# A change to a kernel

A Trainium2 kernel in Tile. Each change is traced through the code before it is run; then its result is given, and at the end why.

## The inputs

From the reference program:

~~~python
D_MODEL = 1024
BATCH = 1
SEQ = 1024
DEPTH = 1
DEC_BATCH = 8
DEC_SEQ = 8
PAST_LEN = 8192
PAGE_SIZE = 128
EPS = 1e-6
POOL_WINDOWS = (2, 4, 8, 16)
N_POOL_GROUPS = len(POOL_WINDOWS)
D_POOL = D_MODEL // 2
POOL_GROUP = D_POOL // N_POOL_GROUPS
POOL_BUF = max(POOL_WINDOWS) - 1
SSM_EXPAND = 2
D_INNER = SSM_EXPAND * D_MODEL
HEAD_DIM = 64
N_HEADS = D_INNER // HEAD_DIM
N_BC_GROUPS = 4
HEADS_PER_GROUP = N_HEADS // N_BC_GROUPS
D_STATE = 128
CONV_W = 4
D_XBC = D_INNER + 2 * N_BC_GROUPS * D_STATE
CHUNK = 128
N_BRANCH = 2
SPLITS = (D_POOL, 2 * D_POOL, 2 * D_POOL + D_INNER, 2 * D_POOL + D_INNER + D_XBC,
          2 * D_POOL + D_INNER + D_XBC + N_HEADS)
IN_COLS = 2 * D_POOL + D_INNER + D_XBC + N_HEADS + N_BRANCH * D_MODEL
kernel_name = "pool_ssd_gated_hybrid_step"
_drawn_inputs = setup_inputs
def setup_inputs(seed: int = 0) -> dict:
    key = jax.random.key(seed)
    ks = jax.random.split(key, 24)
    nrm = lambda k, shape, s: jax.random.normal(k, shape, jnp.float32) * s
    dt0 = jnp.exp(jax.random.uniform(ks[13], (DEPTH, N_HEADS), jnp.float32, np.log(1e-3), np.log(1e-1)))
    return {
        "x_prompt": nrm(ks[0], (BATCH, SEQ, D_MODEL), 1.0),
        "x_sample": nrm(ks[1], (DEC_BATCH, DEC_SEQ, D_MODEL), 1.0),
        "state_pool": nrm(ks[2], (DEPTH, DEC_BATCH, POOL_BUF, D_POOL), 1.0),
        "state_conv": nrm(ks[3], (DEPTH, DEC_BATCH, CONV_W - 1, D_XBC), 1.0),
        "state_ssm": nrm(ks[4], (DEPTH, DEC_BATCH, N_HEADS, HEAD_DIM, D_STATE), 0.5),
        "c_prompt": nrm(ks[5], (BATCH, D_MODEL), 1.0),
        "c_sample": nrm(ks[6], (DEC_BATCH, D_MODEL), 1.0),
        "w_ada": nrm(ks[7], (DEPTH, D_MODEL, 3 * D_MODEL), 0.5 * D_MODEL ** -0.5),
        "b_ada": nrm(ks[8], (DEPTH, 3 * D_MODEL), 0.02),
        "norm_g": 1.0 + nrm(ks[9], (DEPTH, D_MODEL), 0.05),
        "w_in": nrm(ks[10], (DEPTH, D_MODEL, IN_COLS), D_MODEL ** -0.5),
        "conv_w": nrm(ks[11], (DEPTH, CONV_W, D_XBC), CONV_W ** -0.5),
        "conv_b": nrm(ks[12], (DEPTH, D_XBC), 0.02),
        "dt_bias": dt0 + jnp.log(-jnp.expm1(-dt0)),
        "a_log": jnp.log(jax.random.uniform(ks[14], (DEPTH, N_HEADS), jnp.float32, 1.0, 16.0)),
        "d_skip": 1.0 + nrm(ks[15], (DEPTH, N_HEADS), 0.1),
        "ssm_norm_g": 1.0 + nrm(ks[16], (DEPTH, D_INNER), 0.05),
        "pool_w": nrm(ks[17], (DEPTH, N_POOL_GROUPS, POOL_GROUP, POOL_GROUP), POOL_GROUP ** -0.5),
        "pool_scale": 1.0 + nrm(ks[18], (DEPTH, D_POOL), 0.1),
        "w_pool_out": nrm(ks[19], (DEPTH, D_POOL, D_MODEL), D_POOL ** -0.5),
        "w_ssm_out": nrm(ks[20], (DEPTH, D_INNER, D_MODEL), D_INNER ** -0.5),
        "w_o": nrm(ks[21], (DEPTH, D_MODEL, D_MODEL), D_MODEL ** -0.5),
        "final_g": 1.0 + nrm(ks[22], (D_MODEL,), 0.05),
    }
def setup_inputs(seed=0):
    import zlib
    import numpy as np
    out = dict(_drawn_inputs(seed))
    spreads = {}
    factors = {'d_skip': 8.0, 'ssm_norm_g': 7.011, 'pool_scale': 5.987}
    for name, (base, spread) in spreads.items():
        noise = np.random.default_rng([zlib.crc32(name.encode()), seed]).standard_normal(out[name].shape)
        drawn = base * np.exp(spread * noise) if base else spread * noise
        out[name] = __import__('jax').numpy.asarray(drawn.astype(out[name].dtype))
    for name, factor in factors.items():
        out[name] = (out[name] * factor).astype(out[name].dtype)
    return out
~~~

## The kernel

This version passes the check below. Parts that the changes do not touch are left out, as marked.

~~~python
from contextlib import ExitStack
import concourse.bass as bass
import concourse.tile as tile
from concourse import mybir
from concourse.masks import make_identity
from concourse._compat import with_exitstack
F32 = mybir.dt.float32
F32R = mybir.dt.float32r
AF = mybir.ActivationFunctionType
ALU = mybir.AluOpType
PSUM = bass.MemoryType.PSUM
DRAM = bass.MemoryType.DRAM
# ... lines 13 to 15 left out
RAW = 3
TCKW = dict(schedule_with_timeline_sim=True)
P = 128
D = 1024
KT = D // P
SEQ = 1024
NB = 8
NS = 64
T = SEQ + NS
DI = 2048
NH = 32
# ... lines 27 to 37 left out
HF, SB = T // 2, T // 4
FAR = 1e30
@with_exitstack
def tile_pool_ssd_step(
    ctx: ExitStack, tc: tile.TileContext,
    x_prompt, x_sample, state_pool, state_conv, state_ssm, c_prompt, c_sample,
    w_ada, b_ada, norm_g, w_in, conv_w, conv_b, dt_bias, a_log, d_skip, ssm_norm_g,
    pool_w, pool_scale, w_pool_out, w_ssm_out, w_o, final_g,
    y_prompt, y_sample, new_pool_p, new_conv_p, new_ssm_p, new_pool_s, new_conv_s, new_ssm_s,
):
    nc = tc.nc
    uid = [0]
    def nm(s):
        uid[0] += 1
        return f"{s}_{uid[0]}"
# ... lines 53 to 59 left out
    def open_(name, bufs, side="left"):
        cm = tc.tile_pool(name=name, bufs=bufs, side=side, reuse_waits="tile")
        kept.append(cm)
# ... lines 63 to 67 left out
    hs = open_("hs", 3)
    pa = open_("pa", 1)
    right = tc.tile_pool(name="tf", bufs=1, side="right", reuse_waits="tile")
    tfp = right.__enter__()
    def G(shape=(P, T), dt=F32):
        return hp.tile(list(shape), dt, tag="G", name=nm("G"), bufs=8)
    def R(shape=(P, T), dt=F32):
        return hs.tile(list(shape), dt, tag="R", name=nm("R"), bufs=3)
    def Y4(pool, dt=F32R):
        return pool.tile([P, 4, T], dt, tag="Y", name=nm("Y"), bufs=2)
    def PB():
        return psB.tile([P, 512], F32, tag="ps", name=nm("ps"))
    def PA():
        return psA.tile([P, 512], F32, tag="mm", name=nm("mm"))
    def const(shape, name, dt=F32):
        return cp.tile(shape, dt, tag=name, name=name)
    load = nc.sync.dma_start
    store_ = nc.scalar.dma_start
    mm = nc.tensor.matmul
    act = nc.scalar.activation
    V = nc.vector
    ident = const([P, P], "ident")
    make_identity(nc, ident)
    blk = const([NS, NB], "blk")
    nc.gpsimd.memset(blk, 1.0)
    nc.gpsimd.affine_select(blk, blk, [[-8, NB]], ALU.is_ge, 0.0, base=0, channel_multiplier=1)
    nc.gpsimd.affine_select(blk, blk, [[8, NB]], ALU.is_ge, 0.0, base=7, channel_multiplier=-1)
    ones = const([P, P], "ones")
    nc.gpsimd.memset(ones, 1.0)
    eps = const([P, 1], "eps")
    nc.gpsimd.memset(eps, EPS)
    rc = const([P, 15], "rc")
    for t in range(15):
        nc.gpsimd.memset(rc[:, t:t + 1], 1.0 / (t + 1))
# ... lines 102 to 114 stand in the diff
    pscl = vT[:, 40:44]
    def c_turn():
        act(c9, c9, AF.Silu)
        ps = PB()
        for k in range(KT):
            nc.tensor.transpose(ps[:, k * 9:k * 9 + 9], c9[:, k * P:(k + 1) * P], ident[:9, :9])
        V.tensor_copy(scT[:, :, 0:9], ps[:, :72].rearrange("p (k b) -> p k b", b=9))
    def v_turn():
        ps = PB()
        nc.tensor.transpose(ps[:, :44], vb, ident[:44, :44])
        V.tensor_copy(vT, ps[:, :44])
        V.tensor_scalar(vT[:, 8:16], vT[:, 8:16], 1.0, None, ALU.add)
    def split(raw, kept=None, ncols=P, eng=None):
        hi = wp.tile([P, 4, P], F32R, tag="whi", name=nm("whi"), bufs=4)
        lo = wp.tile([P, 4, P], F32R, tag="wlo", name=nm("wlo"), bufs=4)
        ins = act(hi[:, :, :ncols], raw[:, :, :ncols], AF.Copy)
        if kept is not None:
            kept.append(ins.ins)
        (eng or nc.gpsimd).tensor_tensor(lo[:, :, :ncols], raw[:, :, :ncols], hi[:, :, :ncols].bitcast(F32), ALU.subtract)
        return hi, lo
    def raw_(shape=(P, 4, P)):
        return pa.tile(list(shape), F32, tag="raw", name=nm("raw"), bufs=RAW)
    def prep(src, nk):
        out = []
        with tc.high_priority(PRI):
            for k0 in range(0, nk, 4):
                raw = raw_()
                load(raw, src[k0 * P:(k0 + 4) * P, :].rearrange("(k p) c -> p k c", p=P))
                out.append(split(raw))
        return out
    def wcols(c0):
        return lambda: prep(w_in[0, :, c0:c0 + P], KT)
    xr = []
    xbig = [Y4(hs, F32), Y4(hs, F32)]
    ss = const([P, 9], "ss")
    rs = const([P, 9], "rs")
    hh_ = [None] * KT
    hl_ = [None] * KT
    def x_load(i):
        n = P if i < 8 else NS
        xt = R([P, D]) if i == 8 else xbig[i // 4][:, i % 4, :D]
        load(xt[:n], x_prompt[0, i * P:(i + 1) * P, :] if i < 8 else x_sample.rearrange("b t d -> (b t) d"))
        xr.append((xt, n))
    def x_square(i, eng):
        xt, n = xr[i]
        sqj = pa.tile([P, D], F32, tag="rawA", name=nm("sqj"), bufs=3)
        if eng is V:
            V.scalar_tensor_tensor(sqj[:n], xt[:n], 1.0, xt[:n], ALU.mult, ALU.mult, accum_out=ss[:n, i:i + 1])
        else:
            act(sqj[:n], xt[:n], AF.Square, accum_out=ss[:n, i:i + 1])
    def x_root(a, b):
        n = xr[a][1]
        act(rs[:n, a:b], ss[:n, a:b], AF.Sqrt, bias=eps[:n], scale=1.0 / D)
    def x_unit(a, b):
# ... lines 169 to 175 stand in the diff
            tf[k] = tfp.tile([P, T], F32, tag="tf", name=nm("tf"), bufs=8)
        px = PB()
        c = 0
        for i in range((0, *XG)[g3], XG[g3]):
            xt, n = xr[i]
            nc.tensor.transpose(px[:, c:c + n], xt[:n, k * P:(k + 1) * P], ident[:n, :n])
            c += n
        o = BLK[g3][0]
        if eng is not V and k % 2:
            act(tf[k][:, o:o + c], px[:, :c], AF.Copy)
        else:
            V.tensor_copy(tf[k][:, o:o + c], px[:, :c])
    pm, wraw = [None] * 2, {}
    wbig = [Y4(hp, F32), Y4(hp, F32)]
    md = const([P, 16, 9], "md")
    def ada_load(part, k):
        w = wbig[k // 4][:, k % 4, :D] if part == 0 else G((P, D))
        wraw[part, k] = w.rearrange("p (s c) -> p s c", s=2)
        load(wraw[part, k], w_ada[0, k * P:(k + 1) * P, 0:2 * D].rearrange("p (s h c) -> p s h c", s=2, h=2)[:, :, part])
    def ada_mm(part, k):
        if k == 0:
            pm[part] = PB()
        for j in range(4):
            mm(pm[part][32 * j:32 * j + 32, :256], scT[:, k, :], wraw[part, k][:, j // 2, j % 2 * 256:j % 2 * 256 + 256],
               start=(k == 0), stop=(k == KT - 1))
    def ada_end(part):
        mr = pa.tile([P, 256], F32, tag="rawA", name=nm("mr"), bufs=3)
        act(mr, pm[part][:, :256], AF.Copy)
        ps = PB()
        for i in range(2):
            nc.tensor.transpose(ps[:, i * P:(i + 1) * P], mr[:, i * P:(i + 1) * P], ident)
        pv = ps[:, :256].rearrange("p (i j b) -> p j i b", i=2, j=4)
        for s in (1, 0):
            m4 = slice(8 * s + 4 * part, 8 * s + 4 * part + 4)
# ... lines 210 to 219 left out
    def h_make(g3, ks):
# ... lines 221 to 224 left out
        for k in ks:
# ... lines 226 to 236 left out
            if e < w:
                ts_ = t[:, e:w].rearrange("p (b i) -> p b i", i=8)
                V.tensor_tensor(ts_, ts_, sc[:, 1:9].unsqueeze(2).to_broadcast([P, NB, 8]), ALU.mult)
                V.tensor_tensor(ts_, ts_, sh[:, 1:9].unsqueeze(2).to_broadcast([P, NB, 8]), ALU.add)
                act(hi, t, AF.Copy)
# ... lines 242 to 244 left out
    line = [0, {}]
# ... lines 246 to 253 left out
        line[0] = len(traced)
    def gemm(w, rh, rl, nk, done, blocks=GB):
        for _ in gemm_(w, rh, rl, nk, done, blocks):
            pass
    def gemm_(w, rh, rl, nk, done, blocks=GB):
        for o, n in blocks:
            ps = PA()
            for k in range(nk):
                hi, lo = w[k // 4]
                a, b = hi[:, k % 4, :], lo[:, k % 4, :]
                mm(ps[:, :n], a, rh[k][:, o:o + n], start=(k == 0), stop=False)
                mm(ps[:, :n], a, rl[k][:, o:o + n], start=False, stop=False)
                mm(ps[:, :n], b, rh[k][:, o:o + n], start=False, stop=(k == nk - 1))
            with tc.high_priority(PRI):
                done(o, n, ps)
            yield
    dtb = const([P, 2], "dtb")
    Dv = const([P, 16], "Dv")
    cvT = pa.tile([P, 120], F32, tag="cvT", name="cvT")
    def late_loads():
# ... lines 274 to 277 left out
        load(dtb[0:NH, 0:1], dt_bias[0].rearrange("(h o) -> h o", o=1))
# ... lines 279 to 283 left out
        ps = PB()
        nc.tensor.transpose(ps[:, :120], va, ident[:120, :120])
        nc.tensor.transpose(ps[:, 120:136], dx.rearrange("m h r -> m (h r)"), ident[:16, :16])
        V.tensor_copy(cvT, ps[:, :120])
        V.tensor_copy(Dv, ps[:, 120:136])
    def dram(name, shape, dt=F32):
        return dr.tile(list(shape), dt, tag=name, name=name)
    acs_d, E_d, dts_d = dram("acs_d", [9, NH, P]), dram("E_d", [NH, NS]), dram("dts_d", [P, T])
    yp_d = dram("yp", [P, 4, T])
    gs_d = [dram(f"gs{m}", [P, T]) for m in range(8)]
    gp_d = [dram(f"gp{m}", [P, T]) for m in range(8)]
    m1_d = [dram(f"m1{m}", [P, T]) for m in range(8)]
    z_d = [dram(f"z{g}", [P, 4, T]) for g in range(NG)]
    xbc_d = [dram(f"xbc{g}", [P, 6, T]) for g in range(NG)]
    ys_d = [dram(f"ys{g}", [P, 4, NS]) for g in range(NG)]
    wp_d = [dram(f"wp{m}", [P, 2, 4, P]) for m in range(8)]
    ws_d = [[dram(f"ws{g}{m}", [P, 2, 4, P]) for m in range(8)] for g in range(NG)]
    def behind(engine, n=0):
        of = (i for i in reversed(nc.cur_bb.bb.instructions) if i.engine == engine)
# ... lines 303 to 305 left out
    def splits():
# ... lines 307 to 312 left out
        def begin(n):
            raws[n] = gas[0].tile([P, 4, P], F32, tag="pw", name=nm("pw"), bufs=2)
            with tc.issue_after(paced()):
                store_(raws[n], jobs[n][0].rearrange("(k p) c -> p k c", p=P))
        def halve(n):
            raw, gain = raws[n], jobs[n][1]
            hi = gas[0].tile([P, 4, P], F32R, tag="ph", name=nm("ph"), bufs=1)
            with tc.issue_after(paced()):
                if gain is not None:
                    for k in range(4):
                        act(raw[:, k], raw[:, k], AF.Copy, scale=vT[:, gain + k:gain + k + 1])
                act(hi, raw, AF.Copy)
                store_(jobs[n][2][:, 0], hi.bitcast(F32))
            nc.gpsimd.tensor_tensor(raw.bitcast(F32R), raw, hi.bitcast(F32), ALU.subtract)
# ... lines 327 to 329 left out
        at = {}
        for n in range(len(jobs)):
            for f, step in ((end, 5), (begin, 0), (halve, 3)):
                at.setdefault(n * 17 // 5 + step, []).append((f, n))
# ... lines 334 to 340 left out
    def ready(d):
        def ws():
            with tc.high_priority(PRI):
                hi, lo = wtiles()
                load(hi.bitcast(F32), d[:, 0])
                load(lo.bitcast(F32), d[:, 1])
            return [(hi, lo)]
        return ws
    S2, S1, S3 = [None] * 4, [None] * 4, [None] * 4
    def a_part(i, j):
        sl = lambda s: slice(HF * i + SB * s, HF * i + SB * s + SB)
# ... lines 352 to 354 left out
    def s4_part(k, s):
        sl = slice(HF + SB * s, HF + SB * s + SB)
        return hh_[k][:, sl], hl_[k][:, sl]
    def combine():
        L_, R_ = slice(0, HF), slice(HF, T)
        big = []
        def parts(src, hi, lo):
            act(hi, src, AF.Copy)
            V.tensor_tensor(lo, src, hi.bitcast(F32), ALU.subtract)
        def room(lst, k):
            if lst is S1:
                lst[k] = (hs.tile([P, 2, HF], F32R, tag="sq", name="S1", bufs=1) if k == 3 else R((P, 2, HF), F32R))
            else:
                if k == 0:
                    big.append(Y4(hs).rearrange("p k (j n) -> p k j n", j=2))
# ... lines 370 to 375 left out
        for k in range(4):
# ... lines 377 to 381 left out
            act(S2[k][:, 0], a[:, L_], AF.Copy)
# ... lines 383 to 402 left out
    def pair_w(c0, c1, pri, early):
        def run():
            with tc.high_priority(pri):
                raws = []
                for j in range(2):
                    r = pa.tile([P, 4, 2, P], F32, tag="rawA", name=nm("rawA"), bufs=3)
# ... lines 409 to 411 left out
                    else:
                        for t, c in enumerate((c0, c1)):
                            load(r[:, :, t], rows_[:, c:c + P].rearrange("(k p) c -> p k c", p=P))
                    raws.append(r)
            b11, b12, b21, b22 = raws[0][:, :, 0], raws[0][:, :, 1], raws[1][:, :, 0], raws[1][:, :, 1]
            w = []
            def add(x):
                with tc.high_priority(pri):
                    w.append(split(x, highs, eng=V if early else None))
            def diff(dst, x, y, op=ALU.subtract, eng=V):
                with tc.high_priority(pri):
# ... lines 423 to 432 stand in the diff
                add(t2)
                yield
                add(t3)
                yield
                diff(b12, b12, b11)
                add(b12)
                yield
                add(b22)
                yield
            def steps():
                t3, t2 = raw_(), raw_()
                diff(t3, b22, b12)
                yield
                diff(t2, t3, b11, ALU.add)
                add(t2)
                add(t3)
                yield
                diff(b12, b12, b11)
                add(b12)
                add(b21)
                diff(t2, t2, b21, eng=nc.gpsimd)
                add(t2)
                add(b22)
# ... lines 456 to 458 left out
            add(b11)
            prep_q.append(steps())
            return w, prep_q[-1]
        return run
    prep_q = []
    turn = [0]
    def product(w, A, use):
        for s in range(2):
            turn[0] ^= 1
            p = (PA if turn[0] else PB)()[:, :SB]
            for k in range(4):
                hi, lo = w[0][:, k], w[1][:, k]
                ah, al = A(k, s)
                mm(p, hi, ah, start=(k == 0), stop=False)
                mm(p, hi, al, start=False, stop=False)
                mm(p, lo, ah, start=False, stop=(k == 3))
            with tc.high_priority(PRI):
                use(s, p)
    def strassen(w, d0, d1, early=False):
        def tmp(tag):
            return pa.tile([P, 2, SB], F32, tag=tag, name=nm(tag))
# ... lines 480 to 487 left out
        def fourth(s, p):
            out(d1, HF, u3, c2)(s, p)
            add(u2, u2)(s, p)
        s1, u2, u3, c2 = tmp("s1"), tmp("u2"), tmp("u3"), tmp("c2")
        if early:
            def fifth(s, p):
                out(d0, HF, s1, u3, ALU.subtract)(s, u3[:, s])
                out(d1, HF, s1, c2)(s, p)
                add(u2, u2)(s, p)
            product(w[0], a_part(0, 0), lambda s, p: act(s1[:, s], p, AF.Copy))
            yield
            product(w[1], a_part(0, 1), out(d0, 0, s1, c2))
            yield
            product(w[2], a_part(1, 1), lambda s, p: act(u3[:, s], p, AF.Copy))
# ... lines 502 to 510 left out
        product(w[0], a_part(0, 0), lambda s, p: act(s1[:, s], p, AF.Copy))
# ... lines 512 to 523 left out
    def pair(c0, c1, f0, f1, pri=PRI, early=False):
# ... lines 525 to 531 left out
        def run(w):
            w, prep = w
            prep_q.remove(prep)
            for _ in prep:
                pass
            its = [f0, f1]
            for n, _ in enumerate(strassen(w, *[next(it) for it in its])):
                between(n)
                yield
            between(6)
            yield
            for it in its:
                next(it, None)
            later.extend(its)
        get_w = pair_w(c0, c1, pri, early)
        def ws():
            w = get_w()
            for it in (f0, f1):
                next(it)
            return w
        return (ws, opening if early else run)
# ... lines 553 to 561 left out
                step()
            if n in (3, 4, 5) and prep_q:
                next(prep_q[0], None)
            while n == 6 and later:
                step()
    def to_dram(func, dst):
        yield
        def done(o, n, comb, buf):
            s = (o % HF) // SB
            comb(buf[:, s])
            act(buf[:, s], buf[:, s], func)
            if s:
# ... lines 574 to 580 stand in the diff
        o, n = BLK[i]
        ps = PA()
        for kk in range(2):
            for part in (hh_, hl_):
                for r in range(4):
                    k = 4 * kk + r
                    mm(ps[32 * r:32 * r + 32, :n], w[:, k, :], part[k][:, o:o + n].bitcast(F32),
                       start=(kk == 0 and part is hh_), stop=(kk == 1 and part is hl_))
        s = pa.tile([P, HF], F32, tag=("s1", "u2", "u3")[i], name=nm("dts"))
        act(s[:, :n], ps[:, :n], AF.Identity, bias=dtb[:, 0:1])
        store_(dts_d[:, o:o + n], s[:, :n])
    gas = []
    CW_ = SEQ + 3 + 11 * NB
    def GA(shape):
        return gas[0].tile(list(shape), F32, tag="GA", name=nm("GA"), bufs=7)
# ... lines 596 to 598 left out
    def u_unit(gi):
# ... lines 600 to 605 left out
        up = GA([P, CW_])
        us = small([P, NB, 23], "us", 1)
        def done(o, n, comb, buf):
            e = min(o + n, SEQ) - o
            comb(up[:, 15 + o:15 + o + e], 0, e)
            if e < n:
                comb(us[:, :, 15:23], e, n, lambda t: t.rearrange("p (b t) -> p b t", t=8))
        yield done
        V.memset(up[:, 0:15], 0.0)
        ps = PB()
        nc.tensor.transpose(ps[:, :120], stp, ident[:120, :120])
        V.tensor_copy(us[:, :, 0:15], ps[:, :120].rearrange("p (b t) -> p b t", t=15))
        u64 = sm.tile([P, NB, 8], F32, tag="rsm", name=nm("u64"))
        act(u64, us[:, :, 15:23], AF.Copy)
        u15 = sm.tile([P, 27], F32, tag="t27", name=nm("u15"))
        act(u15[:, 0:15], up[:, SEQ:SEQ + 15], AF.Copy)
        yield
        a, av = up, us
        ab = [GA([P, T]) for _ in range(2)]
        for l in range(L):
# ... lines 626 to 628 left out
            bv = small([P, NB, 23], "bv", 2)
# ... lines 630 to 638 left out
        V.tensor_tensor(e[:, :wn - 1], a[:, 15:15 + wn - 1], rc[:, :wn - 1], ALU.mult)
# ... lines 640 to 644 left out
        ps = PB()
        nc.tensor.transpose(ps[:15, :P], u15[:, 0:15], ident)
        nc.tensor.transpose(ps[:NS, P:2 * P], u64.rearrange("p b t -> p (b t)"), ident)
        o15, o64 = [sm.tile([n, P], F32, tag="o27", name=nm("o15")) for n in (15, NS)]
        act(o15, ps[:15, :P], AF.Copy)
        act(o64, ps[:NS, P:2 * P], AF.Copy)
        store_(new_pool_p[0, 0, :, gi * P:(gi + 1) * P], o15)
        store_(new_pool_s[0, :, 7:15, gi * P:(gi + 1) * P], o64)
        y = up[:, :T]
        for o, n in BLK:
            ps = PB()
            mm(ps[:, :n], pwt, d[:, o:o + n], start=True, stop=True)
            act(y[:, o:o + n], ps[:, :n], AF.Copy, scale=pscl[:, gi:gi + 1])
        yp_[gi] = y
        yield 1
    def zp_unit(gi):
        yield
        sz = GA([P, T])
        def done(o, n, comb, buf):
            comb(sz[:, o:o + n])
            act(sz[:, o:o + n], sz[:, o:o + n], AF.Silu)
        yield done
        yield
# ... lines 668 to 673 stand in the diff
        in_line(every, True)
        raws = {}
        def w_load(t, j):
            raws[t, j] = raw_()
            c = C_G + D + t * P
            load(raws[t, j], w_in[0, j * 512:(j + 1) * 512, c:c + P].rearrange("(k p) c -> p k c", p=P))
        w = {}
        def w_split(t, j, eng=None):
            w[t, j] = split(raws[t, j], eng=eng)
        banks = {}
        def products(bi, ks):
            o, n = BLK[bi]
            for t in range(2):
                if (bi, t) not in banks:
                    banks[bi, t] = (PB if (bi, t) in ((1, 1), (2, 0), (2, 1)) else PA)()[:, :n]
            for k in ks:
                for t in range(2):
                    ps = banks[bi, t]
# ... lines 692 to 694 left out
                    mm(ps, a, rh, start=(k == 0), stop=False)
                    mm(ps, b, rh, start=False, stop=False)
                    mm(ps, a, rl, start=False, stop=(k == KT - 1))
        tags = iter(("s1", "u2", "u3", "c2", "s1", "u2"))
        def done(bi, t):
            o, n = BLK[bi]
            buf = pa.tile([P, HF], F32, tag=next(tags), name=nm("g0"))
            act(buf[:, :n], banks[bi, t], AF.Sigmoid)
            store_(gs_d[t][:, o:o + n], buf[:, :n])
        for i in range(9):
            x_load(i)
        for k in range(KT):
            if k == KT - 2:
                w_load(0, 0)
                w_load(1, 0)
            ada_load(0, k)
        for k in range(KT):
            if k == 2:
                w_load(0, 1)
                w_load(1, 1)
            ada_load(1, k)
        late = late_loads()
# ... lines 717 to 722 stand in the diff
        x_square(3, None)
        x_root(2, 4)
        for k in range(4):
            x_turn(0, k, V)
        x_unit(2, 4)
        x_square(4, None)
        x_root(4, 5)
        for k in range(4, 8):
# ... lines 731 to 741 stand in the diff
        for k in range(4, 8):
# ... lines 743 to 764 stand in the diff
        ada_mm(1, 1)
        w_split(0, 1, V)
        w_split(1, 1, V)
        products(1, range(4))
        h_make(2, range(4))
# ... lines 770 to 795 stand in the diff
                next(wst)
            if n < 5:
                next(sums)
        run(wz, hook)
        in_line(every)
    def conv_unit(mc, dst):
        stc = sm.tile([24, P], F32, tag="stc", name=nm("stc"), bufs=4)
        load(stc, state_conv[0, :, :, mc * P:(mc + 1) * P].rearrange("b t c -> (b t) c"))
        yield
        rp = GA([P, CW_])
        seg = rp[:, SEQ + 3:CW_].rearrange("p (b t) -> p b t", t=11)
        V.memset(rp[:, 0:3], 0.0)
        ps = PB()
        nc.tensor.transpose(ps[:, :24], stc, ident[:24, :24])
        act(seg[:, :, 0:3], ps[:, :24].rearrange("p (b t) -> p b t", t=3), AF.Copy)
        def done(o, n, comb, buf):
            e = min(o + n, SEQ) - o
            comb(rp[:, 3 + o:3 + o + e], 0, e)
            if e < n:
                comb(seg[:, :, 3:11], e, n, lambda t: t.rearrange("p (b t) -> p b t", t=8))
        yield done
        t27 = sm.tile([P, 27], F32, tag="t27", name=nm("t27"))
        act(t27[:, 0:24].rearrange("p (s t) -> p s t", t=3),
            rp[:, SEQ:SEQ + 88].rearrange("p (s t) -> p s t", t=11)[:, :, 0:3], AF.Copy)
        act(t27[:, 24:27], rp[:, SEQ + 88:SEQ + 91], AF.Copy)
        n = CW_ - 3
        d = GA([P, CW_])
# ... lines 823 to 827 left out
            if k < 3:
                yield 1
        s64 = sm.tile([P, NB, 8], F32, tag="rsm", name=nm("s64"))
        act(d[:, :SEQ], d[:, :SEQ], AF.Silu)
        act(s64, d[:, SEQ + 3:CW_].rearrange("p (b t) -> p b t", t=11)[:, :, 0:8], AF.Silu)
        store_(dst[:, :SEQ], d[:, :SEQ])
        store_(dst[:, SEQ:], s64.rearrange("p b t -> p (b t)"))
        ps = PB()
        nc.tensor.transpose(ps[:27, :P], t27, ident)
        o27 = sm.tile([27, P], F32, tag="o27", name=nm("o27"))
        act(o27, ps[:27, :P], AF.Copy)
# ... lines 839 to 874 stand in the diff
        nc.gpsimd.affine_select(mask, mask, [[1, P]], ALU.is_ge, 0.0, base=0, channel_multiplier=-1)
        nc.gpsimd.memset(maskS, 1.0)
        nc.gpsimd.affine_select(maskS, maskS, [[8, NB], [1, 8]], ALU.is_ge, 0.0, base=0, channel_multiplier=-1)
        nc.gpsimd.affine_select(maskS, maskS, [[-8, NB], [0, 8]], ALU.is_ge, 0.0, base=0, channel_multiplier=1)
        nc.gpsimd.tensor_copy(blkS.rearrange("p (b i) -> p b i", i=8), blk.unsqueeze(2).to_broadcast([NS, NB, 8]))
        for rr in range(3):
            nc.gpsimd.tensor_copy(blk3[32 * rr:32 * rr + 32], blk[:32, 0:4])
        F = 9 * NH
        s0 = sp.tile([P, 8 * P], F32, tag="dec", name="s0", bufs=2)
        s1 = sp.tile([P, NS], F32, tag="bt", name="s1", bufs=2)
        load(s0, dts_d[:, :SEQ])
        load(s1, dts_d[:, SEQ:])
        A = sp.tile([P, NH], F32, tag="A", name="A", bufs=1)
        load(A, a_log[0].partition_broadcast(P))
# ... lines 889 to 894 left out
        for c0 in (0, 4, 8):
            ps = PB()
# ... lines 897 to 899 left out
            for c in cs:
                n = P if c < 8 else NS
                nc.tensor.transpose(ps[:n, (c - c0) * P:(c - c0 + 1) * P], s0[:, c * P:c * P + n] if c < 8 else s1, ident)
            V.tensor_reduce(x[:, c0 * NH:(c0 + len(cs)) * NH].rearrange("p (c h) -> p c h", h=NH),
                            ps[:, :len(cs) * P].rearrange("p (c r h) -> p c h r", r=4, h=NH),
# ... lines 905 to 918 left out
        for kk in (15, 13, 11, 9, 7, 5, 3):
            V.scalar_tensor_tensor(p, p, 1.0 / kk, s2, ALU.add, ALU.mult)
            if kk in (11, 5):
# ... lines 922 to 926 left out
        V.tensor_tensor(a.rearrange("p (c h) -> p c h", h=NH), dtT,
                        A.unsqueeze(1).to_broadcast([P, 9, NH]), ALU.mult)
# ... lines 929 to 932 left out
        pa_ = PB()
        mm(pa_[:, :256], mask, a[:, :256], start=True, stop=True)
        mm(pa_[:NS, 256:F], maskS.rearrange("p b i -> p (b i)"), a[:NS, 256:F], start=True, stop=True)
        pt = PB()
        mm(pt[:, :256], ones, a[:, :256], start=True, stop=True)
        mm(pt[:NS, 256:F], blkS, a[:NS, 256:F], start=True, stop=True)
        ac = acT.rearrange("p c h -> p (c h)")
        wd = wdT.rearrange("p c h -> p (c h)")
        for n, f in ((P, slice(0, 256)), (NS, slice(256, F))):
# ... lines 942 to 946 left out
        for hf in range(2):
            nc.gpsimd.tensor_copy(sel3[:, hf], ident[:NS, 32 * hf:32 * hf + 32].unsqueeze(1).to_broadcast([NS, 3, 32]))
# ... lines 949 to 952 left out
        ps = PB()
        for hf in range(2):
            mm(ps[:96, hf * NH:(hf + 1) * NH], sel3[:, hf].rearrange("p r i -> p (r i)"), wdt, start=True, stop=True)
        V.tensor_copy(wd3.rearrange("p a h -> p (a h)"), ps[:96, :2 * NH])
        for c0 in range(0, 9, 4):
            cs = range(c0, min(c0 + 4, 9))
            n = sum(P if c < 8 else NS for c in cs)
            ps = PB()
            for c in cs:
                m = P if c < 8 else NS
                nc.tensor.transpose(ps[:NH, (c - c0) * P:(c - c0) * P + m], acT[:m, c, :], ident[:m, :m])
            at = sp.tile([P, 512], F32, tag="xd", name=nm("at"), bufs=2)[:NH]
            V.tensor_copy(at[:, :n], ps[:NH, :n])
            if c0 < NC:
                store_(acs_d[c0:c0 + 4].rearrange("c h t -> h c t"), at.rearrange("h (c t) -> h c t", t=P))
            else:
                store_(acs_d[NC, :, :NS], at[:, :NS])
                E = sp.tile([P, 512], F32, tag="h0", name=nm("E"), bufs=H0B)[:NH]
                act(E[:, :NS], at[:, :NS], AF.Exp, scale=-1.0)
                store_(E_d, E[:, :NS])
    SSTEPS = 18
    def decays(dec, g, c):
        S = P if c < NC else NS
        load(dec, acs_d[c, 8 * g:8 * g + 8, :S].partition_broadcast(S))
    def far(dec, c):
        if c < NC:
            nc.gpsimd.affine_select(dec, dec, [[0, 8], [1, P]], ALU.is_ge, FAR, base=0, channel_multiplier=-1)
        else:
            dS = dec.rearrange("p h (b i) -> p h b i", i=8)
            nc.gpsimd.affine_select(dS, dS, [[0, 8], [8, NB], [1, 8]], ALU.is_ge, FAR, base=0, channel_multiplier=-1)
            nc.gpsimd.affine_select(dS, dS, [[0, 8], [-8, NB], [0, 8]], ALU.is_ge, FAR, base=0, channel_multiplier=1)
# ... lines 984 to 987 left out
    def load_E(E2, g):
        for hh in range(2):
            load(E2[64 * hh:64 * hh + 64],
                 E_d[8 * g:8 * g + 8].rearrange("(q h) t -> h q t", h=2)[hh].partition_broadcast(64))
    def inner(xd, dec, S, state=None, cE=None):
        pi = PB()
        for q in range(4):
            o = [pi[64 * hh:64 * hh + 64, q * S:(q + 1) * S] for hh in range(2)]
            for hh in range(2):
                mm(o[hh], xd[:S, 2 * q + hh, :], dec[:S, 2 * q + hh], start=True, stop=state is None)
            for hh in range(2 if state is not None else 0):
                h = 2 * q + hh
                mm(o[hh], state[:, h * 64:h * 64 + 64], cE[:, h], start=False, stop=True)
        return pi[:, :4 * S].rearrange("p (q i) -> p q i", i=S)
    def spt(shape, tag, bufs, dt=F32):
        return sp.tile(list(shape), dt, tag=tag, name=nm(tag), bufs=bufs)
    def ssd_samples(g):
# ... lines 1005 to 1022 left out
        px = PB()
        for q in range(4):
            nc.tensor.transpose(px[:S, q * P:(q + 1) * P], xb[:, q], ident)
        pc = PB()
        mm(pc[:S, :S], Bf, Cf, start=True, stop=True)
# ... lines 1028 to 1035 left out
        for q in range(4):
            act(t[:, q], xb[:, q], AF.Copy, scale=Dv[:, 4 * g + q:4 * g + q + 1])
# ... lines 1038 to 1122 left out
    gpairs += [gpair(C_G + D + m * P, AF.Sigmoid, gs_d[m:m + 2]) for m in range(2, 8, 2)]
    light = zpairs + gpairs
    heavy = [upair(3)]
    for g in range(NG):
        heavy += [xpair(g, 0), xpair(g, 1), bcpair(g)]
        if g < 3:
            heavy.append(upair(2 - g))
    LAST = 10
    hst = [None] * NG
    CKL = ("sz", "xD", "v")
    def ckt(shape, tag, bufs=2):
        return (cl if tag in CKL else ca if tag in ("dec", "xb", "cE") else ck).tile(list(shape), F32, tag=tag, name=nm(tag), bufs=bufs)
    def finish(g, o, S, v, sz):
# ... lines 1136 to 1145 left out
        act(yhc, v, AF.Copy)
# ... lines 1147 to 1153 left out
    def chunk(g, c):
# ... lines 1155 to 1169 left out
        px = PB()
        for q in range(4):
            nc.tensor.transpose(px[:, q * P:(q + 1) * P], xb[:, q], ident)
        pbc = PB()
        nc.tensor.transpose(pbc[:, :P], Bf, ident)
        mm(pbc[:, P:2 * P], Bf, Cf, start=True, stop=True)
        bt = ckt([P, P], "bt", 2)
        act(bt, pbc[:, :P], AF.Copy)
        if c > 0:
            act(pbc[:, 2 * P:3 * P], Cf, AF.Copy)
        pxv = px.rearrange("p (h d) -> p h d", d=64)
        heads = slice(8 * g, 8 * g + 8)
# ... lines 1182 to 1189 left out
        for q in range(4):
            act(xD[:, q], xb[:, q], AF.Copy, scale=Dv[:, 4 * g + q:4 * g + q + 1])
        yield
        if c == 0:
            yh[g], yl[g] = [Y4(hs if g % 2 else hp) for _ in range(2)]
        pu = PB()
        mm(pu, bt, xw.rearrange("p h d -> p (h d)"), start=True, stop=True)
        pi = inner(xd, dec, P, *((hst[g], cE) if c > 0 else ()))
        hn = ckt([P, 512], "hst", 2)
        if c == 0:
            act(hn, pu, AF.Copy)
# ... lines 1201 to 1208 left out
        if c == NC - 1:
            pt = PB()
            for q in range(4):
                nc.tensor.transpose(pt[:, q * P:(q + 1) * P], hn[:, q * P:(q + 1) * P], ident)
            fo = ckt([P, 4, P], "xD")
            act(fo, pt.rearrange("p (q n) -> p q n", n=P), AF.Copy)
            store_(new_ssm_p[0, 0, 8 * g:8 * g + 8].rearrange("(q h) p n -> (h p) q n", h=2), fo)
    def p_split():
        ph, pl = Y4(hs), Y4(hs)
# ... lines 1218 to 1222 left out
        for gi in range(4):
            act(ph[:, gi], pl[:, gi].bitcast(F32), AF.Copy)
# ... lines 1225 to 1231 left out
    def run_units(units, ahead=1, beside=None):
        pend = {}
        widx = [i for i, u in enumerate(units) if u[0] is not None]
        nxt = 0
        done_w = 0
        for i, (pf, run) in enumerate(units):
            if pf is not None:
                while nxt < len(widx) and nxt <= done_w + ahead:
                    pend[widx[nxt]] = units[widx[nxt]][0]()
                    nxt += 1
                done_w += 1
                it = run(pend.pop(i))
# ... lines 1244 to 1246 left out
            else:
                run(None)
        while later:
            step()
    def plain(f):
        return (None, lambda w: f())
    def weave(main, side):
        out, j = [], 0
        for i, u in enumerate(main):
            out.append(u)
            e = (i + 1) * len(side) // len(main)
            out += side[j:e]
            j = e
        return out
    def to_conv():
        nonlocal right
        right.__exit__(None, None, None)
        right = tc.tile_pool(name="ga", bufs=1, side="right", reuse_waits="tile")
        gas.append(right.__enter__())
    def to_ssd():
# ... lines 1267 to 1270 left out
        right_all.append(sd_cm)
        def one(shape, name):
            return sd.tile(shape, F32, tag=name, name=name, bufs=1)
        mask, maskS, blkS = one([P, P], "mask"), one([NS, NB, 8], "maskS"), one([NS, NS], "blkS")
        dtT, acT, wdT = one([P, 9, NH], "dtT"), one([P, 9, NH], "acT"), one([P, 9, NH], "wdT")
        wd3, blk3, Elb = one([96, 2, NH], "wd3"), one([96, 4], "blk3"), one([P, NC, NH], "Elb")
        right = tc.tile_pool(name="sp", bufs=2, side="right", reuse_waits="tile")
        sp = right.__enter__()
        dt_steps.append(dt_end())
        next(dt_steps[0])
    dt_steps = []
    right_all = []
    sd = sp = mask = maskS = blkS = dtT = acT = wdT = wd3 = blk3 = Elb = None
    def pool_rows():
# ... lines 1285 to 1292 stand in the diff
    acc = [None] * 8
    yh, yl = [None] * NG, [None] * NG
    run_units(units, 1, lambda: next(pre, None))
    side = iter([it for g in range(NG) for it in [ssd_samples(g)] * SSTEPS])
    due, made_ = [0.0], [0]
    FIRST = 14
    def samples_beside():
        due[0] += 1
        if due[0] == 7 * LAST - 4:
            with behind(mybir.EngineType.SP):
                next(p_in)
        if due[0] == 7 * LAST - 3:
            with behind(mybir.EngineType.SP):
                first_g.append(R())
                load(first_g[0], gp_d[0])
                first_ws[0] = ready(wp_d[0])()
        if due[0] == 7 * LAST - 2:
# ... lines 1310 to 1314 left out
        if due[0] == 7 * LAST - 1:
            with behind(mybir.EngineType.Activation):
                next(seq[0])
        if due[0] == 7 * LAST:
# ... lines 1319 to 1324 left out
        while made_[0] < (due[0] - FIRST) * 4 * SSTEPS / (7 * LAST - FIRST - SPARE):
# ... lines 1326 to 1330 left out
    def to_chunks():
        nonlocal right, ca
        right.__exit__(None, None, None)
        right = tc.tile_pool(name="ca", bufs=3, side="right", reuse_waits="tile")
        ca = right.__enter__()
        right_all.append(right)
# ... lines 1337 to 1341 left out
    run_units(light[-LAST:], 1, samples_beside)
# ... lines 1343 to 1350 left out
    right = tc.tile_pool(name="ck", bufs=2, side="right", reuse_waits="tile")
    ck = right.__enter__()
    sq_acc = hs.tile([P, T], F32, tag="sq", name="sq_acc", bufs=1)
    def P_unit(m):
        def run(w):
            if m == 0:
                sg = first_g[0]
            else:
                sg = R()
                with behind(mybir.EngineType.SP):
                    load(sg, gp_d[m])
            def done(o, n, ps):
                V.tensor_tensor(sg[:, o:o + n], ps[:, :n], sg[:, o:o + n], ALU.mult)
            yield from gemm_(w, ph_, pl_, 4, done)
            store_(m1_d[m], sg)
        return (ready(wp_d[m]), run)
    def S_unit(g, m, done):
        def run(w):
            rh = [yh[g][:, q] for q in range(4)]
            rl = [yl[g][:, q] for q in range(4)]
            yield from gemm_(w, rh, rl, 4, done(m))
        return (ready(ws_d[g][m]), run)
    def s_done(m):
        if acc[m] is None:
            acc[m] = G()
            def done(o, n, ps, a=acc[m]):
                act(a[:, o:o + n], ps[:, :n], AF.Copy)
        else:
            def done(o, n, ps, a=acc[m]):
                V.tensor_tensor(a[:, o:o + n], ps[:, :n], a[:, o:o + n], ALU.add)
        return done
    prods = []
    for m in range(8):
        prods.append(P_unit(m))
# ... lines 1385 to 1388 left out
    def pieces():
        ws = first_ws
        nxt = len(ws)
        for i, (pf, run) in enumerate(prods):
            while nxt < len(prods) and nxt <= i + 1:
                ws[nxt] = prods[nxt][0]()
                nxt += 1
            yield from run(ws.pop(i))
    pc_ = pieces()
    wo_d = [dram(f"wo{k}", [P, 2, D]) for k in range(8)]
    def wo_splits():
        raws = {}
        for n in range(18):
# ... lines 1402 to 1407 left out
            if n < 16:
                hi = ck.tile([P, 512], F32R, tag="ph", name=nm("ph"), bufs=1)
                act(hi, raws[n], AF.Copy)
                store_(wo_d[n // 2][:, 0, n % 2 * 512:n % 2 * 512 + 512], hi.bitcast(F32))
# ... lines 1412 to 1460 left out
    ps = PB()
# ... lines 1462 to 1500 left out
    def m_done(m):
        r = R()
        load(r, gs_d[m])
        for j, ps in enumerate(rstd):
# ... lines 1505 to 1509 left out
        def done(o, n, ps):
            s = slice(o, o + n)
            V.tensor_tensor(a[:, s], ps[:, :n], a[:, s], ALU.add)
            if m < 7:
                s = slice(0, T)
                if o + n < T:
                    return
            V.tensor_tensor(a[:, s], a[:, s], r[:, s], ALU.mult)
            (nc.gpsimd if m < 7 else V).tensor_tensor(a[:, s], a[:, s], mt[:, s], ALU.add)
        return done
    def tail_unit(m):
        pf, run_ = S_unit(3, m, m_done)
        def run(w):
            for _ in run_(w):
                pass
            if m < 5:
                wo_prep(m, M)
            if m < 7:
                m_split(m, M8 if m < 4 else G)
            if m < 5:
                with tc.high_priority(PRIO):
                    samples[m]()
# ... lines 1532 to 1534 left out
    slots = [y[:, q] for y in y4 for q in range(4)]
    def late(shape, dt=F32R):
# ... lines 1537 to 1544 left out
        return wp.tile([P, 512], F32, tag=tag, name=nm("half"), bufs=4)
# ... lines 1546 to 1553 left out
    for half in range(2):
# ... lines 1555 to 1564 left out
        for half in range(2):
# ... lines 1566 to 1570 left out
        for half in range(2):
# ... lines 1572 to 1576 left out
        ps = PB()
# ... lines 1578 to 1581 left out
        for half in range(2):
# ... lines 1583 to 1593 left out
            q, s3 = hs.tile([P, T], F32, tag="sq", name="q", bufs=1)[:, :D], const([P, 4], "s3")
# ... lines 1595 to 1633 left out
def kernel(**inputs):
# ... lines 1635 to 1639 left out
    for name in _INS:
        a = _np.ascontiguousarray(inputs[name])
        arrays[f"in_{name}"] = a
        args.append(nc.dram_tensor(f"in_{name}", a.shape, mybir.dt.from_np(a.dtype), kind="ExternalInput").ap())
    for i, (shape, dtype) in enumerate(_OUTS):
        dt = mybir.dt.from_np(_np.dtype(dtype))
        args.append(nc.dram_tensor(f"out_{i}", shape, dt, kind="ExternalOutput").ap())
# ... lines 1647 to 1650 left out
~~~

## The check

Each version is built for the chip and then run in the instruction-level simulator with its race detector on. The run must end, and the outputs must be finite and agree with the reference within bounds. A version can fail by a data race, a semaphore race, a deadlock, NaN or inf, wrong values, a read of memory that it has not written, or a refusal by the build. The simulator fills memory that was never written with NaN and refuses most reads of bytes that still belong to an earlier tile. Tile gives a tile its slot at its first write; tiles of one tag take their slots in the order in which the code first writes them, while other ready work may be reordered; a deadlock over slots is found when the kernel is built. The race detector takes semaphore waits and drains, with what follows from them, as order. Queue order serves between TensorE's matmuls and transposes, except in the row-tile case below; on another engine it does not order a compute instruction's write after an earlier compute instruction's read, whatever the distance. It also counts as data races, when nothing orders them, two engines on one PSUM bank and 32-partition quadrant, reads included; two matmuls from different row tiles of one tiling mode into one bank and quadrant; and two Pool instructions in which different Q7 cores both read or both write the same 16 partitions, the cores being counted from each operand's start partition. A wait on an engine's compute instruction covers its earlier compute instructions. Most reads of SBUF or PSUM bytes last written under another tensor's name are refused, padding included.

## Change 1, to the kernel above

~~~diff
--- before.py
+++ after.py
@@ -102,13 +102,13 @@
     c9 = R([NB + 1, D])
     store_(c9[0:1, :], c_prompt)
     store_(c9[1:NB + 1, :], c_sample)
+    act(rc[:, 0:1], eps, AF.Silu)
+    nc.gpsimd.memset(rc[:, 0:1], 1.0)
     vb = sm.tile([44, P], F32, tag="stc", name="vb", bufs=4)
     store_(vb[0:16, :], b_ada[0, 0:2048].rearrange("(m p) -> m p", p=P))
     store_(vb[16:24, :], norm_g[0].rearrange("(m p) -> m p", p=P))
     store_(vb[24:40, :], ssm_norm_g[0].rearrange("(m p) -> m p", p=P))
     store_(vb[40:44, :], pool_scale[0].rearrange("(m p) -> m p", p=P))
-    act(rc[:, 0:1], eps, AF.Sqrt)
-    nc.gpsimd.memset(rc[:, 0:1], 1.0)
     scT = const([P, KT, 32], "scT")
     nc.gpsimd.memset(scT, 0.0)
     vT = const([P, 44], "vT")
@@ -169,7 +169,7 @@
         n = xr[a][1]
         V.reciprocal(rs[:n, a:b], rs[:n, a:b])
         for i in range(a, b):
-            V.tensor_scalar(xr[i][0][:n], xr[i][0][:n], rs[:n, i:i + 1], None, ALU.mult)
+            (nc.gpsimd if i in (5, 6) else V).tensor_scalar(xr[i][0][:n], xr[i][0][:n], rs[:n, i:i + 1], None, ALU.mult)
     tf = [None] * KT
     def x_turn(g3, k, eng=None):
         if g3 == 0:
@@ -423,10 +423,11 @@
                     eng.tensor_tensor(dst, x, y, op)
             def first_steps():
                 t3, t2 = raw_(), raw_()
+                diff(t3, b22, b12)
+                diff(t2, t3, b11, ALU.add)
+                yield
                 add(b11)
                 add(b21)
-                diff(t3, b22, b12)
-                diff(t2, t3, b11, ALU.add)
                 diff(b21, t2, b21)
                 yield
                 add(b21)
@@ -574,7 +575,7 @@
                 store_(dst[:, o + n - HF:o + n], buf.rearrange("p s n -> p (s n)"))
         yield done
     def dt_w():
-        raw = pa.tile([P, KT, NH], F32, tag="rawA", name="dtw", bufs=3)
+        raw = tfp.tile([P, KT, NH], F32, tag="dtw", name="dtw", bufs=1)
         load(raw, w_in[0, :, C_DT:C_DT + NH].rearrange("(k p) c -> p k c", p=P))
         return raw
     def dt_block(w, i):
@@ -668,6 +669,26 @@
         V.tensor_tensor(sz, yp_[gi], sz, ALU.mult)
         store_(yp_d[:, gi], sz)
         yield 1
+    gate_d = dram("gate_d", [NB + 1, D])
+    gw, gp2 = {}, []
+    def gate_load(k):
+        gw[k] = hs.tile([P, D], F32, tag="sq", name=nm("gk"), bufs=1) if k % 4 == 3 else R((P, D))
+        load(gw[k], w_ada[0, k * P:(k + 1) * P, 2 * D:])
+    def gate_mm(k):
+        if k == 0:
+            gp2.append(PB())
+        for j in range(4):
+            mm(gp2[0][32 * j:32 * j + 32, :256], scT[:, k, :], gw[k][:, 256 * j:256 * j + 256], start=(k == 0), stop=(k == KT - 1))
+    def gate_bias():
+        bg = tfp.tile([P, 256], F32, tag="bg", name="bg", bufs=1)
+        nc.gpsimd.memset(bg, 0.0)
+        for j in range(4):
+            load(bg[32 * j:32 * j + NB + 1], b_ada[0, 2 * D + 256 * j:2 * D + 256 * j + 256].partition_broadcast(NB + 1))
+        return bg
+    def gate_end(bg):
+        V.tensor_tensor(bg, gp2[0][:, :256], bg, ALU.add)
+        for j in range(4):
+            load(gate_d[:, 256 * j:256 * j + 256], bg[32 * j:32 * j + NB + 1])
     def first():
         ET = mybir.EngineType
         every = (ET.PE, ET.Activation, ET.DVE, ET.Pool, ET.SP)
@@ -717,6 +738,7 @@
         next(late)
         x_square(0, V)
         x_square(1, V)
+        c_turn()
         x_root(0, 2)
         x_unit(0, 2)
         x_square(2, None)
@@ -731,11 +753,11 @@
             x_turn(0, k)
         x_unit(4, 5)
         x_square(5, None)
-        x_square(7, V)
         x_square(6, None)
-        x_root(5, 8)
         for k in range(4):
             x_turn(1, k)
+        x_square(7, V)
+        x_root(5, 8)
         x_unit(5, 8)
         x_square(8, None)
         x_root(8, 9)
@@ -743,22 +765,24 @@
             x_turn(1, k)
         x_unit(8, 9)
         v_turn()
-        for k in range(2):
+        ada_mm(0, 0)
+        for k in range(4):
             x_turn(2, k)
-        c_turn()
-        for k in range(2, 4):
-            x_turn(2, k)
-        for k in range(4):
-            ada_mm(0, k)
+            if k % 2:
+                ada_mm(0, 1 + k // 2)
         w_split(0, 0)
         w_split(1, 0)
-        for k in range(4, 8):
-            ada_mm(0, k)
+        ada_mm(0, 3)
         x_turn(2, 4)
+        ada_mm(0, 4)
+        x_turn(2, 5)
+        ada_mm(0, 5)
+        ada_mm(0, 6)
+        ada_mm(0, 7)
+        x_turn(2, 6)
         ada_end(0)
         h_make(0, range(4))
-        for k in range(5, 8):
-            x_turn(2, k)
+        x_turn(2, 7)
         products(0, range(4))
         h_make(1, range(4))
         ada_mm(1, 0)
@@ -770,26 +794,34 @@
         for k in range(2, 8):
             ada_mm(1, k)
         products(2, range(2))
+        dtw = dt_w()
+        run, (wz, wst) = light[0][1], light[0][0]()
+        bg = gate_bias()
+        for k in range(4):
+            gate_load(k)
+        next(wst)
         ada_end(1)
-        dtw = dt_w()
         products(2, range(2, 4))
         for bi in range(3):
             h_make(bi, range(4, 8))
         for bi in range(3):
             products(bi, range(4, 8))
-        run, (wz, wst) = light[0][1], light[0][0]()
+            for k in range(2 * bi, min(2 * bi + 2, 4)):
+                gate_mm(k)
+                gate_load(k + 4)
         next(wst)
-        for bi in range(2):
+        for bi in range(3):
             for t in range(2):
                 done(bi, t)
         sums = combine()
-        next(sums)
-        for t in range(2):
-            done(2, t)
-        next(late, None)
         for i in range(3):
             dt_block(dtw, i)
             next(sums)
+        for k in range(4, 8):
+            gate_mm(k)
+        next(late, None)
+        next(sums)
+        gate_end(bg)
         next(wst)
         def hook(n):
             if 0 < n < 4:
@@ -839,36 +871,6 @@
         store_(new_conv_p[0, 0, :, mc * P:(mc + 1) * P], o27[0:3])
         store_(new_conv_s[0, :, :, mc * P:(mc + 1) * P], o27[3:27])
         yield 1
-    gate_d = dram("gate_d", [NB + 1, D])
-    sel9 = const([P, NB + 1], "sel9")
-    nc.gpsimd.tensor_tensor(sel9, ident[:, 0:9], ident[:, 32:41], ALU.add)
-    nc.gpsimd.tensor_tensor(sel9, sel9, ident[:, 64:73], ALU.add)
-    nc.gpsimd.tensor_tensor(sel9, sel9, ident[:, 96:105], ALU.add)
-    def gate_unit(half):
-        c = slice(2 * D + half * 512, 2 * D + half * 512 + 512)
-        def ws():
-            out = []
-            for j in range(4):
-                w = GA([P, 2, 512])
-                load(w, w_ada[0, 2 * j * P:(2 * j + 2) * P, c].rearrange("(k p) c -> p k c", p=P))
-                out.append(w)
-            return out
-        def run(w):
-            bg = GA([P, 512])[:NB + 1]
-            load(bg, b_ada[0, c].partition_broadcast(NB + 1))
-            pg = PB()
-            for kk in range(2):
-                for r in range(4):
-                    k = 4 * kk + r
-                    mm(pg[32 * r:32 * r + 32, :], scT[:, k, :], w[k // 2][:, k % 2], start=(kk == 0), stop=(kk == 1))
-            gs = pa.tile([P, 512], F32, tag="c2", name=nm("gs"))
-            act(gs, pg, AF.Copy)
-            yield
-            ps = PB()
-            mm(ps[:NB + 1, :], sel9, gs, start=True, stop=True)
-            V.tensor_tensor(bg, ps[:NB + 1, :], bg, ALU.add)
-            store_(gate_d[:, half * 512:half * 512 + 512], bg)
-        return (ws, run)
     H0B = 4
     def dt_end():
         nc.gpsimd.memset(mask, 1.0)
@@ -1285,8 +1287,8 @@
         with behind(mybir.EngineType.SP):
             load(new_pool_s[0, :, 0:7, :], state_pool[0, :, 8:15, :])
     first()
-    units = [plain(to_conv), light[1], gate_unit(0), light[2], gate_unit(1), plain(pool_rows)]
-    units += weave(heavy, light[3:-LAST])
+    units = [plain(to_conv), light[1], plain(pool_rows)]
+    units += weave(heavy, light[2:-LAST])
     pre = splits()
     units.append(plain(lambda: [None for _ in pre]))
     units.append(plain(to_ssd))
~~~

### Trace

1. The diff, hunk by hunk.
 - The warm-up on `rc[:, 0:1]` becomes Silu and moves up.
 - `x_unit` runs tiles 5 and 6 on Pool.
 - `first_steps` does the two diffs, then a new yield, then the adds.
 - `dtw` moves from tag `rawA` to `tfp`.
 - New `gate_load/mm/bias/end` use hs tags `R` and `sq`, one PB bank, `bg` in `tfp` and DRAM `gate_d`.
 - `c_turn`, `x_square(7)`, `x_turn(2,·)`, `ada_mm(0,·)`, `done(2,·)`, the `light[0]` fetch and the second `next(late)` move.
 - `gate_unit` and `sel9` go; the unit list shortens.

2. Warm-up. `act(rc[:, 0:1], eps, AF.Silu)` reads `eps`, memset earlier. The memset after it restores 1.0, which is 1/(0+1). Tile orders the two writes. Closed.

3. Pool in `x_unit`. Operands are fp32 SBUF tiles with a [P,1] pointer scalar, no PSUM. The Trainium skill's GPSIMD page bars PSUM operands. All operands start at partition 0, so each core keeps its own 16 partitions. V writes `rs` by reciprocal first, and Tile puts the semaphore between. Closed.

4. Does moving `x_square(7, V)` behind `x_turn(1, 0..3)` break scaling? `x_turn(0,k)` already runs before `x_unit(2, 4)` and `x_turn(1,k)` before `x_unit(5, 8)`. For the passing code to be right, group 0 must be tiles 0–1, group 1 tiles 2–4 and group 2 tiles 5–8 (448 columns). `x_root(5, 8)` still follows squares 5, 6 and 7. Group 2 is turned after `x_unit(8, 9)`. Closed.

5. Coverage of `ada_mm(0,·)`: 0; then 1 after turn 1; 2 after turn 3; 3; 4; 5, 6, 7. Start at 0, stop at 7, each once. Turns of group 2: 0–3, 4, 5, 6, 7. `h_make(0, range(4))` takes block 0, turned earlier. `scT` is complete since `c_turn` now comes well before. Closed.

6. R slots, three of them. `c9` is first, `x_load(8)` second, gk0 third. gk1 waits for `c9`, freed by `c_turn`. gk2 waits for tile 8, freed by `x_turn(2, 7)`. Both are traced earlier. gk3 takes `sq`. In the product loop, bi=0 does `gate_mm(0)`, load 4, `gate_mm(1)`, load 5. bi=1 does 2, 6, 3, 7. bi=2 has an empty range (4 to 4). gk4..6 take the R slots of gk0..2, and gk7 takes `sq` after `gate_mm(3)`. Each slot is free by an earlier PE instruction.

7. Can `combine` deadlock? Its S1 tiles use R and `sq`, and up to three `next(sums)` are traced before `gate_mm(4..7)` frees gk4..gk7. Suppose an S1 write stalls ACT or DVE in the first `next(sums)`. PE still has `dt_block(1)`, `dt_block(2)`, then `gate_mm(4)`. The dt blocks need PA banks: products hold three PA banks, (0,0), (0,1), (1,0), so psA has at least three slots. Their `done` ACTs are all traced before `combine`, since `for bi in range(3)` precedes it, so three dt banks come free without anything after the stall. gp2 already holds its PB bank, and gk4..7 loads on SP are traced before. PE therefore reaches `gate_mm(7)` without ACT or DVE, and the stall ends. `in_line` is left out; judged by its arguments it orders each listed engine's own stream, which adds no PE-to-ACT edge.

8. PB banks. Live around `ada_end(1)`: (1,1), (2,0), (2,1), `pm[1]`. The transpose bank of `ada_end` follows `act(mr, pm...)` as before. gp2 then needs a bank; the `ada_end` one is freed after its V reads, traced earlier. The next PB, in `late`, comes after all `done` calls have freed the product banks. No cycle.

9. `rawA` (three): the fetch of `light[0]` takes two, and `mr` of `ada_end(1)` takes the third; all earlier squares and `mr` are finished with, and `dtw` has left. `raw` (three): both `w_split` pairs precede `t3, t2 = raw_()`. `whi`/`wlo` (four): the four gate splits take them all, and two of the four hold theirs through `products(2, 4..7)`. The first `next(wst)` now holds only diffs, and `add(b11)` comes with the second, after those products. The yield count matches: one extra yield, one extra `next`. Lines 457–458 of `pair_w` are left out.

10. Values of the gate. `gate_mm` writes quadrants 32j from `scT[:, k, :]` (32 wide, zero padded) against columns 256j. The Trainium skill's PSUM page has `first_mm` clear bits per bank and quadrant, so four column tiles with `start=(k == 0)` stand apart. All 128×256 are written before `V.tensor_tensor(bg, gp2..., bg)`, which has one PSUM input. `bg` is memset, then loaded on rows 32j..32j+8 with bias 2D+256j. The output goes to `gate_d[:, 256j..]`. The columns agree with the removed unit, and K is full 128, so `sel9` is not needed.

11. Space. `tfp` was 8×4352 = 34,816 B; `dtw` adds 8·32·4 = 1,024 and `bg` 1,024, giving 36,864. Its successor `ga` holds at least GA 7×4,460 = 31,220, pw 4,096 and ph 2,048: 37,364. It sits in the same place with the left pools open, so tfp fits. `sq` existed already and 4,096 B is below its 4,352.

12. `next(late, None)` now follows `dt_block`, which reads `dtb` on 128 partitions. The printed load of `dtb` stands ahead of `ps = PB()`; the yield and any fill of rows 32 up are in left-out lines. The first `next(late)` stays ahead and, by the function's name and the PB split, carries the loads. Nothing printed puts `dtb` after the yield. `cvT` and `Dv` are used only later.

13. Tags s1, u2, u3, c2: `done` uses them in the same order (…, s1, u2), then dt_block s1, u2, u3. Pulling `done(2,·)` up keeps that order. `wst` order also keeps `diff(b21, t2, b21)` after `add(b21)` reads b21.

14. Units. Removing `gate_unit` frees GA. `light[2:-LAST]` in `weave` puts later light units no earlier than before. `gate_d` is written in `first` and read in the tail; the successor of `tfp` opens with `reuse_waits="tile"`, so its tiles on `bg`'s bytes wait for the `bg` DMAs.

15. Weighing. The riskiest new access is the S1 slot wait against `gate_mm(4..7)`, closed by the `done` calls before `combine` and by PE's independence. The remaining doubt is the unseen yield in `late_loads` and the unseen body of `in_line`. The forecast is that the check passes.

Verdict before the run: it passes the check (chance of passing: 80 in 100).

### Result

The version passed the check. It also gave the right result on a Trainium2 chip.

## Why change 1 passed

A near version deadlocked:

~~~text
DeadlockException: Deadlock detected!
Tile R_101_773 (needed by I-774, InstDMACopy from kernel.py::676) is waiting for a slot of tag 'R' of pool 'hs' (bufs=3); all of that tag's slots are held by R_84_660, R_85_662, R_86_664.
Tile mr_90_672 (needed by I-673, InstActivation from kernel.py::203) is waiting for a slot of tag 'rawA' of pool 'pa' (bufs=3); all of that tag's slots are held by dtw_648, rawA_82_650, rawA_83_652.
If the tiles on a line above must be live at the same time, raise bufs= for their tag or give some of them another tag.
  line 1649, in kernel: with tile.TileContext(nc, **TCKW) as tc:
~~~

From that version to this one:

~~~diff
--- before.py
+++ after.py
@@ -576,5 +576,5 @@
         yield done
     def dt_w():
-        raw = pa.tile([P, KT, NH], F32, tag="rawA", name="dtw", bufs=3)
+        raw = tfp.tile([P, KT, NH], F32, tag="dtw", name="dtw", bufs=1)
         load(raw, w_in[0, :, C_DT:C_DT + NH].rearrange("(k p) c -> p k c", p=P))
         return raw
~~~

The tightest place is `rawA`, three slots. `dtw = dt_w()` and the fetch `light[0][0]()`, which takes two `rawA` tiles, are both traced before `ada_end(1)`, whose `mr` needs a third. The line that keeps it right is `tfp.tile([P, KT, NH], F32, tag="dtw", name="dtw", bufs=1)`: `dtw` has its own slot, so `mr` gets the third one.

In the near version `dtw` was a `rawA` tile. The message lists the holders as dtw_648, rawA_82_650 and rawA_83_652, with mr_90_672 waiting (I-673, an activation). `dtw` is last read by `dt_block`, traced after `products(bi, range(4, 8))`. Those products need `h_make(bi, range(4, 8))`, which needs the modulation that `ada_end(1)` makes from `mr`; its final write stands in left-out lines. The fetched pair is also read by the splits after the products. So no holder comes free before `mr`.

The other line follows from this: R_101_773 (I-774) is a `gate_load` copy waiting on `R` slots whose readers, likely `gate_mm(0)` to `gate_mm(2)`, stand behind the same products. The rule is in the message: tiles that must be live at the same time need more `bufs=` for their tag, or another tag. Only the pool, the tag and the `bufs=` of `dtw` differ between the versions.

The trace in hindsight. Step 9 decided it: the fetch takes two `rawA` slots, `mr` takes the third, and "`dtw` has left". The near version's message bears out that count exactly. Step 15 ranked the S1 slot wait as riskiest; no run shows that wait failing, and step 7 closes it from printed lines except for `in_line`. Step 10 reaches a true end by a false reason: "K is full 128" held in the removed `gate_unit` too. There `sel9` added up four quadrants that each held the partial sum of two `k`; in `gate_mm` each quadrant sums all eight `k` for its own 256 columns, so nothing is left to add. Recounted: 34,816 + 1,024 + 1,024 = 36,864 B, against 31,220 + 4,096 + 2,048 = 37,364 B. Steps 7, 9 and 12 leaned on left-out lines: `in_line`, the end of `pair_w`, and the yield in `late_loads`, where step 12 inferred the loads from the function's name. The pass settles that these places do not break this version, in the simulator and in the reported chip result.

To carry over. When a change moves an allocation ahead of another user of the same tag, count the tiles of that tag live at that point, and check whether any holder's last reader depends on the tile still waiting for a slot.
